# A change to a kernel

A Trainium2 kernel in Tile. Each change is traced through the code before it is run; then its result is given, and at the end why.

## The inputs

From the reference program:

~~~python
D_MODEL = 2048
BATCH = 1
SEQ = 256
DEPTH = 2
CHUNK = 64
LEFT_CHUNKS = 8
BAND = (LEFT_CHUNKS + 1) * CHUNK
MAX_REL = 128
N_MEM = 256
MIX_WIDTH = D_MODEL
A_WIDTH = MIX_WIDTH // 2
A_HEADS = 8
A_HEAD_DIM = A_WIDTH // A_HEADS
B_WIDTH = MIX_WIDTH // 4
B_HEADS = 4
B_DV = B_WIDTH // B_HEADS
B_DK = B_DV // 2
B_KEY_WIDTH = B_HEADS * B_DK
GATE_RANK = 16
GATE_TAU = 16.0
M_WIDTH = MIX_WIDTH // 4
M_HEADS = 4
M_HEAD_DIM = M_WIDTH // M_HEADS
IN_SPLITS = (A_WIDTH, A_WIDTH, A_WIDTH, A_WIDTH,
             B_KEY_WIDTH, B_KEY_WIDTH, B_WIDTH, B_WIDTH, GATE_RANK,
             M_WIDTH, M_WIDTH)
IN_WIDTH = sum(IN_SPLITS)
VALUE_SPLITS = (2, 6)
DEEPNORM_ALPHA = (2.0 * DEPTH) ** 0.25
DEEPNORM_BETA = (8.0 * DEPTH) ** -0.25
LN_EPS = 1e-5
RMS_EPS = 1e-6
NEG_INF = -1e30
kernel_name = "hybrid_chunk_attn_gla_mem_deepnorm"
_drawn_inputs = setup_inputs
def setup_inputs(seed: int = 0) -> dict:
    key = jax.random.key(seed)
    ks = jax.random.split(key, 12)
    f32 = jnp.float32
    x = jax.random.normal(ks[0], (BATCH, SEQ, D_MODEL), f32)
    mem = jax.random.normal(ks[1], (N_MEM, D_MODEL), f32)[None].repeat(BATCH, axis=0) \
        + 0.1 * jax.random.normal(ks[2], (BATCH, N_MEM, D_MODEL), f32)
    col_scale = jnp.concatenate([
        jnp.full((n,), DEEPNORM_BETA if i in VALUE_SPLITS else 1.0, f32) for i, n in enumerate(IN_SPLITS)])
    w_in = jax.random.normal(ks[3], (DEPTH, D_MODEL, IN_WIDTH), f32) * (D_MODEL ** -0.5) * col_scale
    a_rel_bias = 0.1 * jax.random.normal(ks[4], (DEPTH, A_HEADS, 2 * MAX_REL + 1), f32)
    b_gate_w = jax.random.normal(ks[5], (DEPTH, GATE_RANK, B_KEY_WIDTH), f32) * (GATE_RANK ** -0.5)
    b_gate_b = 0.1 * jax.random.normal(ks[6], (DEPTH, B_KEY_WIDTH), f32)
    b_norm_g = 1.0 + 0.02 * jax.random.normal(ks[7], (DEPTH, B_DV), f32)
    kv_scale = jnp.concatenate([jnp.ones((M_WIDTH,), f32), jnp.full((M_WIDTH,), DEEPNORM_BETA, f32)])
    w_mem_kv = jax.random.normal(ks[8], (DEPTH, D_MODEL, 2 * M_WIDTH), f32) * (D_MODEL ** -0.5) * kv_scale
    w_out = jax.random.normal(ks[9], (DEPTH, MIX_WIDTH, D_MODEL), f32) * (MIX_WIDTH ** -0.5) * DEEPNORM_BETA
    ln_g = 1.0 + 0.02 * jax.random.normal(ks[10], (DEPTH, D_MODEL), f32)
    ln_b = 0.02 * jax.random.normal(ks[11], (DEPTH, D_MODEL), f32)
    return {"x": x, "mem": mem, "w_in": w_in, "a_rel_bias": a_rel_bias, "b_gate_w": b_gate_w,
            "b_gate_b": b_gate_b, "b_norm_g": b_norm_g, "w_mem_kv": w_mem_kv, "w_out": w_out,
            "ln_g": ln_g, "ln_b": ln_b}
def setup_inputs(seed=0):
    import zlib
    import numpy as np
    out = dict(_drawn_inputs(seed))
    spreads = {}
    factors = {'mem': 7.456,
     'a_rel_bias': 8.0,
     'b_gate_w': 3.844,
     'b_gate_b': 8.0,
     'b_norm_g': 8.0,
     'w_mem_kv': 6.515}
    for name, (base, spread) in spreads.items():
        noise = np.random.default_rng([zlib.crc32(name.encode()), seed]).standard_normal(out[name].shape)
        drawn = base * np.exp(spread * noise) if base else spread * noise
        out[name] = __import__('jax').numpy.asarray(drawn.astype(out[name].dtype))
    for name, factor in factors.items():
        out[name] = (out[name] * factor).astype(out[name].dtype)
    return out
~~~

## The kernel

This version passes the check below. Parts that the changes do not touch are left out, as marked.

~~~python
import math
from contextlib import ExitStack
import concourse.bass as bass
import concourse.tile as tile
from concourse import mybir
from concourse._compat import with_exitstack
F32 = mybir.dt.float32
F32R = mybir.dt.float32r
I32 = mybir.dt.int32
U8 = mybir.dt.uint8
AF = mybir.ActivationFunctionType
ALU = mybir.AluOpType
AX = mybir.AxisListType
PE = mybir.EngineType.PE
DVE = mybir.EngineType.DVE
P = 128
D = 2048
T = 256
L = 2
CH = 64
NEG = -1e30
ALPHA = (2.0 * L) ** 0.25
LN_EPS = 1e-5
RMS_EPS = 1e-6
LEVELS = (32, 16, 8, 4, 2, 1)
WO_N = 4
G_MK, G_MV, G_BQK, G_AQ0, G_AK0, G_AQ1, G_AK1, G_MQ, G_BZ, G_AZ0, G_AZ1, G_MZ, G_WO = range(13)
AHEAD = 4000
# ... lines 29 to 35 left out
):
    nc = tc.nc
    pe, dve, act, pool, sp = nc.tensor, nc.vector, nc.scalar, nc.gpsimd, nc.sync
    ctx.enter_context(tc.manual_schedule(engines={PE, mybir.EngineType.SP, mybir.EngineType.Pool}))
    waiting, active, side, done, now, linear = [], [], [], set(), [0], []
    def tick(share=1.0):
        now[0] += share
        for e in [e for e in side if e[1] <= now[0]]:
            side.remove(e)
            after = next(e[0], None)
            if after is not None:
                side.append((e[0], now[0] + after))
            else:
                done.add(e[0])
        while True:
            while waiting and len(active) < (3 if all(g in done for g in linear) else 2):
                active.append((waiting.pop(0), 0))
            due = [e for e in active if e[1] <= now[0]]
            if not due:
                return
            active.remove(due[0])
            g = due[0][0]
            after = next(g, None)
            if after is not None:
                active.append((g, now[0] + after))
                return
            done.add(g)
    def finish(gens):
        while not all(g in done for g in gens):
            tick()
    def enter(name, bufs=1, **kw):
        return ctx.enter_context(tc.tile_pool(name=name, bufs=bufs, **kw))
# ... lines 68 to 71 left out
    hd = enter("hd", 1)
    tp = enter("tp", 3)
    sc = enter("sc", 8)
# ... lines 75 to 79 left out
    def nm(s):
        uid[0] += 1
        return f"{s}_{uid[0]}"
    def mm(o, l, r, start, stop):
        pe.matmul(o, l, r, start=start, stop=stop, skip_group_check=True)
    def bank():
        return psa.tile([P, 512], F32, name=nm("bk"), tag="bk")
    def scratch(shape, dtype=F32):
        return sc.tile(shape, dtype, name=nm("sc"), tag="sc")
    def small(shape, tag, bufs=1):
        return sm.tile(shape, F32, name=nm(tag), tag=tag, bufs=bufs)
    ident = cst.tile([P, P], F32, name="ident")
    lmask = cst.tile([P, 6, CH], U8, name="lmask")
    eps = cst.tile([P, 3], F32, name="eps")
    def operand():
        x = opp.tile([P, 4, 2, T], F32R, name=nm("x"), tag="x")
        return x[:, :, 0], x[:, :, 1], x.rearrange("p j h t -> p j (h t)")
    def placed_here(ins):
        return tc.keep_in_program_order(ins)
    def parts(hi, lo, src, keep=lambda ins: ins, behind=lambda ins: ins):
        behind(keep(act.copy(hi, src)))
        keep(dve.tensor_tensor(lo, src, hi.bitcast(F32), op=ALU.subtract))
    def load_quarter(src):
        with tc.high_priority(AHEAD):
            raw = wp.tile([P, 4, T], F32, name=nm("raw"), tag="raw")
            x = operand()
            sp.dma_start(raw, src)
            parts(x[0], x[1], raw)
        return x
    def piece(src, n, kp=2, home=None, behind=lambda ins: ins):
        with tc.high_priority(AHEAD):
            raw = wp.tile([P, kp, n], F32, name=nm("raw"), tag="raw")
            if home is None:
                hi, lo = (wp.tile([P, kp, n], F32R, name=nm(w), tag=w) for w in ("wh", "wl"))
# ... lines 114 to 132 left out
    def resident_quarter(q, src):
        with tc.high_priority(AHEAD):
            x = operand()
            sp.dma_start(early[:, q], src)
            parts(x[0], x[1], early[:, q])
        return x
    def first_pieces(p, x):
# ... lines 140 to 143 left out
        raws, his, los = ([wp.tile([P, 2, 512], dt, name=nm(n), tag=n) for _ in range(2)]
                          for n, dt in (("raw", F32), ("wh", F32R), ("wl", F32R)))
        def x_part(j):
            sp.dma_start(xraw[:, j], xsrc[:, j])
            if p == j.start == 0:
                dve.tensor_copy(x[0][:, j], xraw[:, j])
                dve.tensor_tensor(x[1][:, j], xraw[:, j], x[0][:, j].bitcast(F32), op=ALU.subtract)
            else:
                parts(x[0][:, j], x[1][:, j], xraw[:, j])
        def split(i, at):
            parts(his[i][at], los[i][at], raws[i][at])
        if p < 2:
# ... lines 156 to 181 left out
    def first_memory(mv, each):
        memq = []
        accv = psd.tile([P, 2, 512], F32, name=nm("acc"), tag="acc")
        acck = psd.tile([P, 2, 512], F32, name=nm("acc"), tag="acc")
        def values_of(p, w, *kk):
            if p == 0 and kk == (0,):
                (wh, wl), (xh, xl, _) = w, memq[0]
                for cs in (slice(0, 256), slice(256, 512)):
                    for i, (a, b) in enumerate(((xh, wh), (xl, wh), (xh, wl))):
                        for t in range(2):
                            mm(accv[:, t, cs], a[:, 0, t * P:(t + 1) * P], b[:, 0, cs], i == cs.start == 0, False)
                return
            as_piece([accv[:, t] for t in range(2)], memq, w, p * 2, kk)
        def keys_of(p, w, *kk):
            as_piece([acck[:, t] for t in range(2)], memq, w, p * 2, kk)
        late = None
        for p in range(8):
# ... lines 199 to 209 left out
            elif p > 1:
                if p == 7:
                    each(p)
                    parts(*mv, accv, placed_here)
                    keys_of(6, late, 0, 1)
                keys_of(p, k, 0, 1)
# ... lines 216 to 218 left out
    def as_products(o, t, xq, w, kt, kk, first=0):
        wh, wl = w
        xh, xl, _ = xq[kt // 4]
        j, ts = kt % 4, slice(t * P, (t + 1) * P)
        mm(o, xh[:, j, ts], wh[:, kk], kt == first, False)
        mm(o, xl[:, j, ts], wh[:, kk], False, False)
        mm(o, xh[:, j, ts], wl[:, kk], False, kt == 15)
    def as_piece(o, xq, w, kt0, kks=range(2)):
        wh, wl = w
        for low in range(2):
            for kk in kks:
                xh, xl, _ = xq[(kt0 + kk) // 4]
                j = (kt0 + kk) % 4
                for t in range(2):
                    ts = slice(t * P, (t + 1) * P)
                    if low:
                        mm(o[t], xh[:, j, ts], wl[:, kk], False, kt0 + kk == 15)
                    else:
                        mm(o[t], xh[:, j, ts], wh[:, kk], kt0 + kk == 0, False)
                        mm(o[t], xl[:, j, ts], wh[:, kk], False, False)
    def as_group(src, xq, n, kp=2, first=None, need={}, pinned=0):
        acc = psd.tile([P, 2, 512], F32, name=nm("acc"), tag="acc")
        for pc in range(16 // kp):
            if first is not None and pc % 2 == 0:
                xq.append(load_quarter(first[pc // 2]))
            finish(need.get(pc, ()))
            w = piece(src[pc], n, kp, None, placed_here if pc < pinned else lambda ins: ins)
            as_piece([acc[:, t, :n] for t in range(2)], xq, w, pc * kp, range(kp))
            tick(n / 512)
        return acc
    def rsqrt(dst, src, n, epsc):
        v = small([P, n], f"rs_v{n}")
        u = small([P, n], f"rs_u{n}")
        act.activation(u, src, AF.Sqrt, bias=eps[:, epsc:epsc + 1])
        dve.tensor_scalar(v, src, LN_EPS if epsc == 0 else RMS_EPS, -0.5, op0=ALU.add, op1=ALU.mult)
        dve.reciprocal(dst, u)
        dve.tensor_tensor(u, dst, dst, op=ALU.mult)
        dve.tensor_tensor(u, u, v, op=ALU.mult)
        dve.scalar_tensor_tensor(dst, u, 1.5, dst, op0=ALU.add, op1=ALU.mult)
    def gla_inputs(l):
        gw = sm.tile([P, 256], F32R, name=nm("gw"), tag="gw")
        raw = hd.tile([48, 256], F32, name=nm("gwraw"), tag="pairs0")
# ... lines 261 to 264 left out
        pool.memset(gw.bitcast(F32), 0.0)
        tc.keep_in_program_order(act.copy(gw[:48], raw))
        tc.keep_in_program_order(dve.tensor_tensor(gw[32:48], raw[32:], gw[32:48].bitcast(F32), op=ALU.subtract))
        sp.dma_start(gb, gate_b[l])
        sp.dma_start(ng, norm_g[l])
        return gw, gb, ng
    def gla(gw, gb, ng, gq, gk, lrT, dg, asv, ys):
        yraw = ys[0]
        gqf = gq.rearrange("p b t -> p (b t)")
        gkf = gk.rearrange("p b t -> p (b t)")
        pairs = [hd.tile([P, 4, CH], F32, name=nm("pairs"), tag=f"pairs{par}") for par in range(2)]
        def products(kl, ql, pb):
            for t in range(2):
                for b in range(2):
                    for half in range(2):
                        for par in range(2):
                            rs = slice(par * 64, par * 64 + 64)
                            c0 = b * T + t * P + half * CH
                            mm(pb[par][half * CH:(half + 1) * CH, (t * 2 + b) * CH:(t * 2 + b + 1) * CH],
                               kl[rs, c0:c0 + CH], ql[rs, c0:c0 + CH], True, True)
        def keep(lev, pb):
            for par in range(2):
                pv = pb[par].rearrange("p (g c) -> p g c", c=CH)
                dve.copy_predicated(pairs[par], lmask[:, lev].unsqueeze(1).to_broadcast([P, 4, CH]), pv)
        eye = scratch([P, CH])
        dve.tensor_tensor(eye, ident[:, :CH], ident[:, CH:], op=ALU.add)
        for par in range(2):
            own = dg.rearrange("p (g r) -> p r g", r=2)[:, par]
            dve.scalar_tensor_tensor(pairs[par], own.unsqueeze(2).to_broadcast([P, 4, CH]), 0.125,
                                     eye.unsqueeze(1).to_broadcast([P, 4, CH]), op0=ALU.mult, op1=ALU.mult)
        yield 4
        pl = bank()
        for b in range(2):
            mm(pl[:, b * T:(b + 1) * T].rearrange("p (t a j) -> p t a j", t=2, j=32), gw[:, b * P:(b + 1) * P],
               lrT.rearrange("p a (t j) -> p t a j", t=2), True, True)
        xx = scratch([P, 512])
        for b in range(2):
            act.activation(xx[:, b * T:(b + 1) * T], pl[:, b * T:(b + 1) * T], AF.Identity, bias=gb[:, b:b + 1])
        na = scratch([P, 512])
        dve.scalar_tensor_tensor(na, xx, -1.0, xx, op0=ALU.mult, op1=ALU.min)
        act.activation(na, na, AF.Exp)
        act.activation(na, na, AF.Ln, bias=1.0)
        dve.scalar_tensor_tensor(xx, xx, 0.0, na, op0=ALU.min, op1=ALU.subtract)
        b_ = hd.tile([P, 512], F32, name=nm("b"), tag="gb_")
        reset = scratch([P, 512])
        pool.memset(reset, 1.0)
        pool.memset(reset.rearrange("p (g c) -> p g c", c=CH)[:, :, 0:1], 0.0)
        dve.tensor_tensor_scan(b_, reset, xx, 0.0, op0=ALU.mult, op1=ALU.add)
        bc = b_.rearrange("p (g c) -> p g c", c=CH)
        def decayed(s, home=None):
            kl, ql = (scratch([P, 512]) for _ in range(2)) if home is None else home
            bm = b_.rearrange("p (g c) -> p g c", c=2 * s)
            dve.tensor_tensor(ql.rearrange("p (g c) -> p g c", c=2 * s), bm,
                              bm[:, :, s - 1:s].to_broadcast([P, 512 // (2 * s), 2 * s]), op=ALU.subtract)
            act.activation(ql, ql, AF.Abs)
            act.activation(ql, ql, AF.Exp, scale=-1.0 / 16)
            dve.tensor_tensor(kl, gkf, ql, op=ALU.mult)
            dve.tensor_tensor(ql, gqf, ql, op=ALU.mult)
            return kl, ql
# ... lines 324 to 328 left out
        yield 1
        eb = scratch([P, 512])
        act.activation(eb, b_, AF.Exp, scale=1.0 / 16)
        elast = small([P, 8], "elast")
        dve.tensor_copy(elast, eb.rearrange("p (g c) -> p g c", c=CH)[:, :, CH - 1])
        qe = hd.tile([P, 512], F32, name=nm("qe"), tag="qe")
        dve.tensor_tensor(qe, gqf, eb, op=ALU.mult)
        kd = scratch([P, 512])
        dve.tensor_tensor(kd.rearrange("p (g c) -> p g c", c=CH),
                          bc[:, :, CH - 1:CH].to_broadcast([P, 8, CH]), bc, op=ALU.subtract)
        act.activation(kd, kd, AF.Exp, scale=1.0 / 16)
        dve.tensor_tensor(kd, gkf, kd, op=ALU.mult)
        kdT = hd.tile([P, 4, P], F32, name=nm("kdT"), tag="st")
        turned(P, (kdT, kd), order="p b (j g) -> p g b j")
# ... lines 343 to 345 left out
        def neighbours():
            work = scratch([P, 512])
            e, sums, back, near = (work[:, i:i + n] for i, n in ((0, 256), (256, 16), (272, 16), (288, 8)))
            prod, blocks = scratch([P, 512]), scratch([P, 512])
            q2, k2, b2, p2 = (x.rearrange("p (i two) -> p i two", two=2) for x in (gqf, gkf, b_, prod))
            dve.tensor_tensor(e, b2[:, :, 1], b2[:, :, 0], op=ALU.subtract)
# ... lines 352 to 355 left out
            dve.transpose(blocks.rearrange("p (g j) -> p g j", j=32), prod.rearrange("p (g j) -> p g j", j=32))
            dve.tensor_reduce(sums.rearrange("p (h g) -> p g h", h=4), blocks.rearrange("p (g h i) -> p g h i", h=4, i=32), AX.X, ALU.add)
            home = drm.tile([P, 16], F32, name=nm("home"), tag="home16")
            pool.dma_start(home, sums)
            near = near.rearrange("p (r c) -> p r c", r=2)
            def reads():
                for h in range(4):
                    pool.dma_start(back[h * 32:(h + 1) * 32].rearrange("p (d g) -> p d g", d=4),
                                   home[:, h * 4:h * 4 + 4].rearrange("(d j) g -> j d g", d=4))
                yield 2
                parts_of = back.rearrange("p (r i b t) -> p i r b t", r=2, i=2, b=2)
                dve.tensor_tensor(near.rearrange("p r (t b) -> p r b t", t=2), parts_of[:, 0], parts_of[:, 1], op=ALU.add)
            side.append((reads(), now[0] + 2))
            return near
        def levels(which):
            pb = [[bank() for _ in range(2)] for _ in which[::2]]
            halves = [[p[:, i % 2 * 256:i % 2 * 256 + 256] for p in pb[i // 2]] for i in range(len(which))]
            for lev, half in zip(which, halves):
                products(*decay[lev], half)
            return halves
# ... lines 376 to 385 left out
        for t in range(2):
            for b in range(2):
                for half in range(2 - t):
                    rs = slice(half * 64, half * 64 + 64)
                    for par in range(2):
                        h, g = 2 * b + par, b * 2 + t
                        mm(kv[half][par * 64:par * 64 + 64, (t * 2 + b) * P:(t * 2 + b + 1) * P],
                           kdT[rs, par * 2:par * 2 + 2].rearrange("p a (j g) -> p g (a j)", g=4)[:, g],
                           asv[rs, t, 16 + h * P:16 + (h + 1) * P], True, True)
        keep(4, halves[0])
        for par in range(2):
            dve.copy_predicated(pairs[par], lmask[:, 5].unsqueeze(1).to_broadcast([P, 4, CH]),
                                near[:, par].unsqueeze(2).to_broadcast([P, 4, CH]))
        st = hd.tile([P, 3, 2, P], F32, name=nm("st"), tag="st")
        for c in range(3):
            t = c // 2
            src = kv[c % 2].rearrange("p (g c) -> p g c", c=P)[:, t * 2:t * 2 + 2]
            if c == 0:
                dve.tensor_copy(st[:, 0], src)
            else:
                for b in range(2):
                    dve.scalar_tensor_tensor(st[:, c, b], st[:, c - 1, b], elast[:, b * 4 + c:b * 4 + c + 1],
                                             src[:, b], op0=ALU.mult, op1=ALU.add)
        yield 4
        on = [yraw[:, 2 * par:2 * par + 2].rearrange("p c (g d) -> p (c g) d", d=P) for par in range(2)]
        ms = small([P, 8], "ms")
        sq = scratch([P, P])
        po = [bank() for _ in range(2)]
        far = [bank() for _ in range(2)]
        at = [slice(i * CH, (i + 1) * CH) for i in range(2)]
        for t in range(2):
            for b in range(2):
                g = t * 2 + b
                for half in range(2):
                    for par in range(2):
                        h = 2 * b + par
                        mm(po[half][at[par], g * P:(g + 1) * P], pairs[par][at[half], g],
                           asv[at[half], t, 16 + h * P:16 + (h + 1) * P], g == 0, False)
        for odd, even in ((1, 2), (3, None)):
            for b in range(2):
                for c in (odd, even):
                    if c is not None:
                        for par in range(2):
                            g = (c // 2) * 2 + b
                            half = c % 2
                            o = (po[half] if half == par else far[par])[at[half], g * P:(g + 1) * P]
                            first = half != par and b == 0 and c < 3
                            if g == c == 3:
                                o, first = far[par][:CH, :P], par == 0
                            mm(o, qe[at[par], b * T + c * CH:b * T + (c + 1) * CH], st[at[par], c - 1, b], first, True)
        for par in range(2):
            for half in range(2):
                act.copy(on[par][at[half]], po[half][at[par]].rearrange("p (g c) -> p g c", c=P))
            half = 1 - par
            gs = slice(0, 3) if half else slice(2, 4)
            for r, o in ((on[par][at[half], gs], far[par][at[half]].rearrange("p (g c) -> p g c", c=P)[:, gs]),
                         (on[par][CH:, 3], far[par][:CH, :P])):
                dve.tensor_tensor(r, r, o, op=ALU.add)
            for g in range(4):
                act.activation(sq, on[par][:, g], AF.Square, scale=1.0 / math.sqrt(P),
# ... lines 446 to 451 left out
    def gla_gate(acc, yraw):
        accv = acc.rearrange("p t (b r d) -> p r t b d", b=2, r=2)
        for par in range(2):
            sz = scratch([P, 2, 2, P])
            act.activation(sz, accv[:, par], AF.Silu)
            on = yraw[:, 2 * par:2 * par + 2].rearrange("p t (b d) -> p t b d", d=P)
            dve.tensor_tensor(on, on, sz, op=ALU.mult)
    def gla_turned(yraw, ng, y):
        yT = []
        for par in range(2):
            yT.append(hd.tile([P, 4, P], F32, name=nm("yT"), tag=("gq", "gk")[par]))
            turned(P, (yT[par], yraw[:, 2 * par:2 * par + 2].rearrange("p t d -> p (t d)")))
            yield 2 + 8 * par
        for par in range(2):
            for t in range(2):
                for b in range(2):
                    hi, lo = (x.rearrange("p k (t a j) -> p k t a j", t=2, j=32)[:, b * 2 + par, t] for x in y[:2])
                    src = yT[par].rearrange("p a (t b j) -> p t b a j", t=2, j=32)[:, t, b]
                    placed_here(act.activation(hi, src, AF.Copy, scale=ng[:, 0:1]))
                    placed_here(dve.scalar_tensor_tensor(lo, src, ng[:, 0:1], hi.bitcast(F32), op0=ALU.mult, op1=ALU.subtract))
            yield 1
    def gated(zT, yraw, heads, y):
        while not all(h in done for h in heads):
            yield 1
        for j in range(0, 4, 2):
            gz = scratch([P, 2, T])
            for t in range(2):
                z, o, r = (zT[:, t].rearrange("p a (k j) -> p k a j", j=32)[:, j:j + 2],
                           *(x[:, :, t * P:(t + 1) * P].rearrange("p k (a j) -> p k a j", j=32) for x in (gz, yraw[:, j:j + 2])))
                placed_here(dve.tensor_tensor(o, z, r, op=ALU.mult))
            parts(y[0][:, j:j + 2], y[1][:, j:j + 2], gz, placed_here)
    def placed(raw, place):
        if place is not None:
            for t in range(2):
                place(raw[:, t].rearrange("p a (g j) -> p g a j", j=32),
                      lambda x: x[:, :, t * P:(t + 1) * P].rearrange("p g (a j) -> p g a j", j=32))
        return
        yield
    def turned(n, *todo, order="p b (g j) -> p g b j"):
        homes = []
        for _, src in todo:
            blocks = scratch([P, 4, n])
            dve.transpose(blocks.rearrange(order, j=32), src.rearrange("p (g b j) -> p g b j", b=4, j=32))
            homes.append(drm.tile([P, 4, n], F32, name=nm("home"), tag=f"home{n}"))
            pool.dma_start(homes[-1], blocks)
        def reads():
            for (dst, _), home in zip(todo, homes):
                for b in range(4):
                    pool.dma_start(dst[b * 32:(b + 1) * 32], home[:, b].rearrange("(a i) n -> i a n", a=4))
            return
            yield
        side.append((reads(), now[0] + 2))
    SCALE = P ** -0.5
    def a_head(h, load_bias, bias, q, k, asv, y):
        pb = bank()
        pv = pb.rearrange("p (a j) -> p a j", j=32)
        mm(pv[:, 0:4], q[:, 0:128], k[:, 0:4], True, True)
        mm(pv[:, 4:12], q[:, 128:256], k, True, True)
        s = scratch([P, 384])
        dve.scalar_tensor_tensor(s, pb[:, :384], SCALE, bias[h], op0=ALU.mult, op1=ALU.add)
        mx = small([P, 2], "mx", 4)
        zs = small([P, 2], "zs", 4)
        own = (slice(0, 128), slice(128, 384))
        for t in range(2):
            dve.tensor_reduce(mx[:, t:t + 1], s[:, own[t]], AX.X, ALU.max, negate=True)
        for t in range(2):
            act.activation(s[:, own[t]], s[:, own[t]], AF.Exp, bias=mx[:, t:t + 1], accum_out=zs[:, t:t + 1])
        dve.reciprocal(zs, zs)
        for t in range(2):
            dve.tensor_scalar(s[:, own[t]], s[:, own[t]], zs[:, t:t + 1], None, op0=ALU.mult)
        pT = tp.tile([P, 4, 96], F32, name=nm("pT"), tag="pT")
        turned(96, (pT, s))
        v0 = 528 + h * P
        pv = pT.rearrange("p a (g j) -> p g a j", j=32)
        made = []
        def split():
            for n, src in ((256, pv[:, 0:2]), (P, asv[:, 0, v0:v0 + P])):
                both = hd.tile([P, 2 * n], F32R, name=nm("sc"), tag=(("gq", "gk") if n == 256 else ("pairs0", "pairs1"))[h % 2])
                made.append((both[:, :n], both[:, n:]))
                hi, lo = (x.rearrange("p (t a j) -> p t a j", t=2, j=32) if n == 256 else x for x in made[-1])
                parts(hi, lo, src, placed_here)
            return
            yield
        three = h in (0, 1, 7)
        if three:
            side.append((split(), now[0] + (7 if h else 9)))
        yield 9
        if h < 4:
            load_bias(h + 4)
        po = bank()
        if three:
            while not made:
                yield 1
            (ph, pl), (vh, vl) = made
            mm(po[:, :256], vh, ph, True, False)
            mm(po[:, :256], vl, ph, False, False)
            mm(po[:, :256], vh, pl, False, False)
        else:
            mm(po[:, :256].rearrange("p (t a j) -> p t a j", t=2, j=32), asv[:, 0, v0:v0 + P], pv[:, 0:2], True, False)
        mm(po[:, P:256].rearrange("p (a j) -> p a j", j=32), asv[:, 1, v0:v0 + P], pv[:, 2], False, True)
        act.copy(y, po[:, :256])
        yield 2
    def m_head(h, q, mk, mv, y, laid):
        while not all(g in done for g in laid):
            yield 1
        pb = bank()
        for t in range(2):
            o = pb[:, t * 256:(t + 1) * 256]
            qh, ql = (x[:, h, t * P:(t + 1) * P] for x in q)
            kh, kl = (x[:, h] for x in mk)
            mm(o, qh, kh, True, False)
            mm(o, ql, kh, False, False)
            mm(o, qh, kl, False, True)
        mx = small([P, 2], "mx", 4)
        zs = small([P, 2], "zs", 4)
        dve.tensor_reduce(mx, pb.rearrange("p (t m) -> p t m", t=2), AX.X, ALU.max, negate=True)
        dve.tensor_scalar(mx, mx, SCALE, None, op0=ALU.mult)
        s = scratch([P, 2, 256])
        for t in range(2):
            act.activation(s[:, t], pb[:, t * 256:(t + 1) * 256], AF.Exp, bias=mx[:, t:t + 1], scale=SCALE, accum_out=zs[:, t:t + 1])
        dve.reciprocal(zs, zs)
        for t in range(2):
            dve.tensor_scalar(s[:, t], s[:, t], zs[:, t:t + 1], None, op0=ALU.mult)
        pT = hd.tile([P, 4, 128], F32, name=nm("pT"), tag="qe" if h % 2 else "gb_")
        turned(128, (pT, s.rearrange("p t m -> p (t m)")))
        yield 10
        ph, pl = scratch([P, 2, 256], F32R), scratch([P, 2, 256], F32R)
        for t in range(2):
            parts(*(x.rearrange("p m (t a j) -> p t m a j", t=2, j=32)[:, t] for x in (ph, pl)),
                  pT.rearrange("p a (t m j) -> p t m a j", t=2, j=32)[:, t], placed_here)
        yield 2
        po = bank()
        for m in range(2):
            vh, vl = (x[:, m, h * P:(h + 1) * P] for x in mv)
            mm(po[:, 0:256], vh, ph[:, m], m == 0, False)
            mm(po[:, 0:256], vl, ph[:, m], False, False)
            mm(po[:, 0:256], vh, pl[:, m], False, m == 1)
        act.copy(y, po[:, :256])
        yield 2
    def landed(x, xT, q, gT):
        hi, lo, _ = x
        xv = xT.rearrange("p t a (k j) -> p k t a j", j=32)
        for j in range(0, 4, 2):
            y = scratch([P, 2, T])
            for jj in range(2):
                kt = q * 4 + j + jj
                src, g, b = xv[:, j + jj], gT[:, kt:kt + 1], gT[:, 16 + kt:17 + kt]
                o = y[:, jj].rearrange("p (t a j) -> p t a j", t=2, j=32)
                if jj == 0:
                    placed_here(act.activation(o, src, AF.Identity, bias=b, scale=g))
                else:
                    placed_here(dve.tensor_scalar(o, src, g, b, op0=ALU.mult, op1=ALU.add))
            parts(hi[:, j:j + 2], lo[:, j:j + 2], y, placed_here)
            yield 1
    def transposed(xq, gbT):
        raw, gT = gbT
        pt = bank()
        pe.transpose(pt[:, :P], raw, ident)
        dve.tensor_copy(gT, pt[:, :32])
        for q in range(1):
            x = operand()
            hi, lo, _ = x
            xq.append(x)
            for j in range(0, 4, 2):
                pt = bank()
                y = scratch([P, 2, T])
                for jj in range(2):
                    kt = q * 4 + j + jj
                    for t in range(2):
                        pe.transpose(pt[:, jj * T + t * P:jj * T + (t + 1) * P], res[:, t, kt * P:(kt + 1) * P], ident)
                with tc.high_priority(AHEAD // 4):
                    for jj in range(2):
                        kt = q * 4 + j + jj
                        src, g, b = pt[:, jj * T:(jj + 1) * T], gT[:, kt:kt + 1], gT[:, 16 + kt:17 + kt]
                        if jj == 0:
                            act.activation(y[:, jj], src, AF.Identity, bias=b, scale=g)
                        else:
                            dve.tensor_scalar(y[:, jj], src, g, b, op0=ALU.mult, op1=ALU.add)
                    parts(hi[:, j:j + 2], lo[:, j:j + 2], y)
                yield 1
    def restored(gb):
        for n in range(WO_N):
            for t in range(2):
                r = res[:, t, columns(n)]
                tc.keep_in_program_order(dve.tensor_tensor(r, r, gb[n][0], op=ALU.mult))
                dve.tensor_tensor(r, r, gb[n][1], op=ALU.add)
                yield 2
    def columns(n):
        return slice(n * 512, (n + 1) * 512)
    def wo_pieces(l, n):
        if n < 3:
            return [w512[l, G_WO + n, pc] for pc in range(8)]
        return [[w256[l, i, pc // 2][:, pc % 2 * 512:pc % 2 * 512 + 512] for i in range(2)] for pc in range(8)]
    def add_residual(n, t, acc, stats, halves=2):
        r = res[:, t, columns(n)]
        dve.scalar_tensor_tensor(r, r, ALPHA, acc, op0=ALU.mult, op1=ALU.add)
        for i in range(halves):
            dve.bn_stats(stats[:, t, 2 * n + i], r[:, i * 256:(i + 1) * 256])
    def norm_between(stats):
# ... lines 651 to 657 left out
        for n in range(WO_N):
            for t in range(2):
# ... lines 660 to 662 left out
                else:
                    dve.tensor_scalar(r, r, rstd[:, t:t + 1], nmr[:, t:t + 1], op0=ALU.mult, op1=ALU.add)
    def norm_columns(l):
        raw = hd.tile([P, P], F32, name=nm("gbrow"), tag="pairs0")
        pool.memset(raw, 0.0)
        for i, src in enumerate((ln_g, ln_b)):
            pool.dma_start(raw[i * 16:i * 16 + 16], src[l].rearrange("(k p) -> k p", p=P))
        return raw, hd.tile([P, 32], F32, name=nm("gbT"), tag="pairs1")
    def norm_rows(l, rows):
        for i in range(2):
            cs = slice(i * 1024, (i + 1) * 1024)
            raw, hi, lo, both = (hd.tile([P, 1024], F32R if j else F32, name=nm("gbrow"), tag="qk", bufs=4)
# ... lines 675 to 677 left out
            yield 4
            parts(hi[:2], lo[:2], raw[:2], placed_here)
            yield 1
            for at in (0, 4):
                pool.dma_start(both[at:at + 2], hi[:2])
                pool.dma_start(both[at + 2:at + 4], lo[:2])
            rows.append(both)
    def norm_last(accs, rest, stats, gb, rows, more):
        n = WO_N - 1
        mvt, rstd = [], []
        nparts = hd.tile([P, P], F32R, name="nparts", tag="qe")
        nt = sm.tile([P, 2, 4], F32R, name="nt1", tag="nt1")
# ... lines 690 to 693 left out
        def centred(i, t, c0=0, c1=512):
            r = res[:, t, i * 512 + c0:i * 512 + c1]
            dve.scalar_tensor_tensor(r, r, mvt[t][:, 0:1], gb[i][0][:, c0:c1], op0=ALU.subtract, op1=ALU.mult)
        def scales(t, meanwhile):
            dve.bn_aggr(mvt[t], stats[:, t])
            u, v = small([P, 1], f"rs_u{t}"), small([P, 1], f"rs_v{t}")
            act.activation(u, mvt[t][:, 1:2], AF.Sqrt, bias=eps[:, 0:1])
            dve.tensor_scalar(v, mvt[t][:, 1:2], LN_EPS, -0.5, op0=ALU.add, op1=ALU.mult)
            meanwhile()
            dve.reciprocal(rstd[t], u)
            dve.scalar_tensor_tensor(u, rstd[t], v, rstd[t], op0=ALU.mult, op1=ALU.mult)
            dve.scalar_tensor_tensor(rstd[t], u, 1.5, rstd[t], op0=ALU.add, op1=ALU.mult)
        def scales_and_rows():
            t = 1
            dve.bn_aggr(mvt[t], stats[:, t])
            both = small([P, 4], "rs_u1")
            half, quarter, v, r = (both[:, i:i + 1] for i in range(4))
            act.activation(half, mvt[t][:, 1:2], AF.Sqrt, bias=eps[:, 2:3], scale=0.25)
            dve.tensor_scalar(quarter, mvt[t][:, 1:2], LN_EPS, 0.25, op0=ALU.add, op1=ALU.mult)
            dve.tensor_scalar(v, mvt[t][:, 1:2], LN_EPS, -0.0625, op0=ALU.add, op1=ALU.mult)
            mean = mvt[t][:, 0:1].to_broadcast([P, 2])
            dve.tensor_scalar(nt[:, 0, 0:4:2], mean, -1.0, None, op0=ALU.mult)
            dve.scalar_tensor_tensor(nt[:, 1, 0:4:2], mean, -1.0, nt[:, 0, 0:4:2].bitcast(F32), op0=ALU.mult, op1=ALU.subtract)
            dve.reciprocal(r, half)
            hi = nt[:, 0, 1:4:2]
            dve.scalar_tensor_tensor(hi, quarter.to_broadcast([P, 2]), r, half.to_broadcast([P, 2]), op0=ALU.mult, op1=ALU.add)
            dve.scalar_tensor_tensor(std, quarter, r, half, op0=ALU.mult, op1=ALU.add)
            dve.scalar_tensor_tensor(v, r, v, r, op0=ALU.mult, op1=ALU.mult)
            dve.tensor_tensor(nt[:, 1, 1:4:2], std.to_broadcast([P, 2]), hi.bitcast(F32), op=ALU.subtract)
            dve.scalar_tensor_tensor(rstd[t], v, 0.75, r, op0=ALU.add, op1=ALU.mult)
        def offsets(i, o):
            mm(o, nparts[:8], rows[i // 2][:8, i % 2 * 512:i % 2 * 512 + 512], False, True)
        def store(t, cs, queue=sp):
            queue.dma_start(out[t * P:(t + 1) * P, cs], res[:, t, cs])
        def result(i, t, c0=0, c1=512, queue=sp):
            cs = slice(i * 512 + c0, i * 512 + c1)
            r = res[:, t, cs]
            dve.scalar_tensor_tensor(r, r, rstd[t], gb[i][1][:, c0:c1], op0=ALU.mult, op1=ALU.add)
            store(t, cs, queue)
        with tc.manual_schedule(engines={DVE, mybir.EngineType.Activation}):
# ... lines 734 to 739 left out
            with tc.high_priority(AHEAD):
# ... lines 741 to 743 left out
                o = [psd.tile([P, 2, 512], F32, name=nm("acc"), tag="acc")[:, 0], bank(), bank()]
                for i in (1, 2, 0):
                    mm(o[i], ident, res[:, 1, columns(i)], True, False)
                r = res[:, 1, n * 512 + 256:n * 512 + 512]
                dve.tensor_tensor(r, r, rest, op=ALU.add)
                dve.bn_stats(stats[:, 1, 2 * n + 1], r)
                scales_and_rows()
                pt = bank()
                pe.transpose(pt[:8, :P], nt.rearrange("p a b -> p (a b)").bitcast(F32), ident)
                act.copy(nparts[:8], pt[:8, :P])
                centred(n, 1, 0, 256)
                result(n, 1, 0, 256)
# ... lines 756 to 767 left out
    for _ in range(9):
        mm(idle[:, :P], zeros, zeros, True, True)
    res = per.tile([P, 2, D], F32, name="res")
    early = res.rearrange("p t d -> p (t d)").rearrange("p (q j t) -> p q j t", q=4, t=T)
# ... lines 772 to 774 left out
    for l in range(L):
        def halves(g):
            return [[w512[l, g, h * 4 + pc // 2][:, pc % 2 * 512:pc % 2 * 512 + 512] for h in range(2)] for pc in range(8)]
        def staged(g, x, raw, place, later=9):
            return laid_out(as_group(halves(g), x, 512), raw, place, later)
        def laid_out(acc, raw, place, later=9):
            raw = raw.rearrange("p (t a) n -> p t a n", t=2) if raw.shape[2] == P else raw.rearrange("p (t a) (b n) -> p t (a b) n", t=2, n=P)
            turned(P, *((raw[:, t], acc[:, t]) for t in range(2)))
            gen = placed(raw, place)
            side.append((gen, now[0] + (6 if place is None else later)))
            return [gen]
        mk = [per.tile([P, 4, T], F32R, name=nm("mk"), tag=f"mk{i}") for i in range(2)]
        mv = [per.tile([P, 2, 512], F32R, name=nm("mv"), tag=f"mv{i}") for i in range(2)]
        xq = []
        if l == 0:
            def each(p):
                if p in (2, 4, 6, 7):
                    xq.append(resident_quarter(len(xq), xT[len(xq)]))
            raw = hd.tile([P, 4, T], F32, name=nm("qk"), tag="qk", bufs=4)
            laid_out(first_memory(mv, each), raw, lambda src, at: parts(at(mk[0]), at(mk[1]), src, placed_here))
        else:
            memq = []
            parts(*mv, as_group(w512[l, G_MV], memq, 512, 2, memT))
            gens = [transposed(xq, gbT), restored(gb)]
            waiting.append(gens[0])
            def rest():
                for q, xT in turns.items():
                    xq.append(operand())
                    yield from landed(xq[q], xT, q, gbT[1])
            side.append((rest(), now[0] + 6))
            raw = hd.tile([P, 4, T], F32, name=nm("qk"), tag="qk", bufs=4)
            mkey = staged(G_MK, memq, raw, lambda src, at: parts(at(mk[0]), at(mk[1]), src, placed_here), 12)
            finish(gens[:1])
        gq = hd.tile([P, 2, T], F32, name=nm("gq"), tag="gq")
        gk = hd.tile([P, 2, T], F32, name=nm("gk"), tag="gk")
        raw = hd.tile([P, 4, T], F32, name=nm("qk"), tag="qk", bufs=4)
        def place(src, at):
            placed_here(act.mul(at(gq), src[:, :2], 0.125))
            placed_here(dve.tensor_copy(at(gk), src[:, 2:]))
        acc = as_group(halves(G_BQK), xq, 512, pinned=0 if l else 1)
        early_gens = laid_out(acc, raw, place)
        qk = scratch([P, 2, 256])
        dve.tensor_copy(qk, acc[:, :, 256:])
        dve.tensor_tensor(qk, acc[:, :, :256], qk, op=ALU.mult)
        dg = small([P, 8], "ms")
        dve.tensor_reduce(dg, qk.rearrange("p t (h d) -> p (t h) d", d=64), AX.X, ALU.add)
        if l > 0:
            waiting.append(gens[1])
        gp = gla_inputs(l)
        if l == 0:
            sp.dma_start(ident, ident_d)
            lm = wp.tile([P, 6, CH], I32, name="lm", tag="raw")
            sp.dma_start(lm, lmask_d)
            dve.tensor_copy(lmask, lm)
        asv = per.tile([P, 2, 1552], F32, name=nm("asv"), tag="asv")
        def values(c0, n):
            src = [[w388[l, j, pc].rearrange("p (k n) -> p k n", k=2)[:, :, max(c0 - j * 388, 0):min(c0 + n - j * 388, 388)]
                    for j in range(c0 // 388, (c0 + n - 1) // 388 + 1)] for pc in range(8)]
            acc = as_group(src, xq, n)
            act.copy(asv[:, :, c0:c0 + n], acc[:, :, :n])
        lr = hd.tile([P, 2, P], F32R, name=nm("lr"), tag="qe")
        pool.memset(lr.bitcast(F32), 0.0)
        values(0, 512)
        for i in (0, 32):
            act.copy(lr[:, :, i:i + 16], asv[:, :, :16])
        dve.tensor_tensor(lr[:, :, 16:32], asv[:, :, :16], lr[:, :, :16].bitcast(F32), op=ALU.subtract)
        lrT = sm.tile([P, 4, 64], F32R, name=nm("lrT"), tag="lrT")
        pool.memset(lrT[64:].bitcast(F32), 0.0)
        blocks = scratch([P, 2, 64])
        dve.transpose(blocks.rearrange("p b (t j) -> p t b j", j=32), lr[:, :, :64].bitcast(F32).rearrange("p t (b j) -> p t b j", j=32))
        home = drm.tile([P, 2, 64], F32, name=nm("home"), tag="home64")
        pool.dma_start(home, blocks)
        def gate_reads(lrT=lrT, home=home):
            for b in range(2):
                pool.dma_start(lrT[b * 32:(b + 1) * 32].bitcast(F32), home[:, b].rearrange("(a i) n -> i a n", a=4))
            return
            yield
        side.append((gate_reads(), now[0] + 1))
        values(512, 264)
        def load_res(i):
            if l == 0:
                sp.dma_start(res[:, :, columns(i)], xn.rearrange("(t p) d -> p t d", p=P)[:, :, columns(i)])
        bias = {}
        def load_bias(h):
            bias[h] = hd.tile([P, 384], F32, name=nm("bias"), tag="bias", bufs=4)
            sp.dma_start(bias[h], relw[l, h])
# ... lines 861 to 864 left out
        yraw = [per.tile([P, 4, T], F32, name=nm("yr"), tag=f"yr{i}") for i in range(4)]
        finish(early_gens)
        gens = [[gla(*gp, gq, gk, lrT, dg, asv, yraw)]]
        waiting.extend(gens[0])
        linear[:] = gens[0]
        def staged_queries():
            q = []
            def place(src, at):
                if not q:
                    q.extend(hd.tile([P, 4, T], F32R, name=nm("mq"), tag="qk", bufs=4) for _ in range(2))
                parts(at(q[0]), at(q[1]), src, placed_here)
            return q, staged(G_MQ, xq, yraw[3], place)
        for half in range(2):
            q, k = (hd.tile([P, 4, T], F32, name=nm("qk"), tag="qk", bufs=4) for _ in range(2))
            laid = staged(G_AQ0 if half == 0 else G_AQ1, xq, yraw[3], lambda src, at, q=q: placed_here(act.copy(at(q), src)))
            load_res(half * 2)
            if half == 0:
# ... lines 882 to 892 left out
            kv = k.rearrange("p x y -> p (x y)").rearrange("p (ta g j) -> p g ta j", g=4, j=32)
            gens.append([a_head(half * 4 + h, load_bias, bias, q[:, h], kv[:, h], asv, yraw[1 + half][:, h]) for h in range(4)])
            waiting.extend(gens[-1])
        gens.append([m_head(h, mq[0], mk, mv, yraw[3][:, h], mq[1]) for h in range(4)])
# ... lines 897 to 901 left out
        gens[0] = [gla_turned(yraw[0], gp[2], yq[0])]
        side.append((gens[0][0], now[0]))
        need = {}
        for i, g in ((1, G_AZ0), (2, G_AZ1), (3, G_MZ)):
            acc = as_group(halves(g), xq, 512)
            yq.append(operand())
            zT = hd.tile([P, 2, 4, P], F32, name=nm("zT"), tag="qk", bufs=4)
            sz = [scratch([P, 512]) for _ in range(2)]
            for t in range(2):
                act.activation(sz[t], acc[:, t], AF.Silu)
            turned(P, *((zT[:, t], sz[t]) for t in range(2)))
            need[i * 2] = [gated(zT, yraw[i], gens[i], yq[i])]
            side.extend((x, now[0] + 10) for x in need[i * 2])
        finish(gens[0])
        last = l == L - 1
        stats = small([P, 2, 2 * WO_N, 6], "stats")
        gb = []
        def load_norm(n):
            for dst, src in zip(gb[n], (ln_g, ln_b)):
                pool.dma_start(dst, src[l:l + 1, columns(n)].to_broadcast([P, 512]))
        rows = []
        if last:
            side.append((norm_rows(l, rows), now[0] + 10))
        for n in range(WO_N):
            if last:
# ... lines 927 to 929 left out
            if last and n == WO_N - 1:
                accs = [psd.tile([P, 2, 512], F32, name=nm("acc"), tag="acc")[:, 0], bank()]
                rest = bank()[:, :256]
                both = [operand()[2].rearrange("p (h k) n -> p h k n", h=2),
                        per.tile([P, 2, 2, 512], F32R, name=nm("late"), tag="asv")]
                homes = {pc: (x[:, 0], x[:, 1]) for pc, x in zip((2, 3), both)}
                for i, pc in enumerate((4, 5)):
                    homes[pc] = [per.tile([P, 2, 512], F32R, name=nm("late"), tag=f"yr{2 * i + k}") for k in range(2)]
                ws = [piece(src[pc], 512, 2, homes.get(pc)) for pc in range(8)]
                def products(o, t, kts, cs=slice(0, 512), first=0):
                    for kt in kts:
                        as_products(o, t, yq, [w[:, :, cs] for w in ws[kt // 2]], kt, kt % 2, first)
                products(accs[0], 0, range(16))
                def more(i):
                    if i == 0:
                        products(accs[1], 1, range(12))
                        products(accs[1][:, :256], 1, range(12, 16), slice(0, 256))
                    else:
                        products(rest, 1, range(12, 16), slice(256, 512), 12)
# ... lines 949 to 952 left out
            accs = {n: psd.tile([P, 2, 512], F32, name=nm("acc"), tag="acc") for n in ((0, 1) if n == 1 else (n,))}
# ... lines 954 to 965 left out
        if not last:
            for n in range(WO_N):
                both = per.tile([P, 2, 512], F32, name=nm("gb"), tag=f"yr{n}")
# ... lines 969 to 973 left out
            for q in range(1, 4):
                turns[q] = hd.tile([P, 2, 4, P], F32, name=nm("xT"), tag="qk", bufs=4)
# ... lines 976 to 981 left out
    def kmajor(a):
        return np.ascontiguousarray(a.T.reshape(4, 4, P, T).transpose(0, 2, 1, 3))
    def pack(w):
        n = w.shape[1]
        return w.reshape(8, 2, P, n).transpose(0, 2, 1, 3).reshape(8, P, 2 * n)
    def halves(w):
        return w.reshape(4, 4, P, 2, 256).transpose(3, 0, 2, 1, 4).reshape(8, P, 1024)
# ... lines 989 to 1033 left out
def kernel(**inputs):
# ... lines 1035 to 1038 left out
    args = [
        nc.dram_tensor(n, a.shape, mybir.dt.from_np(a.dtype), kind="ExternalInput").ap()
        for n, a in arrays.items()
    ]
    args.append(nc.dram_tensor("out", (T, D), F32, kind="ExternalOutput").ap())
# ... lines 1044 to 1048 left out
~~~

## The check

Each version is built for the chip and then run in the instruction-level simulator with its race detector on. The run must end, and the outputs must be finite and agree with the reference within bounds. A version can fail by a data race, a semaphore race, a deadlock, NaN or inf, wrong values, a read of memory that it has not written, or a refusal by the build. The simulator fills memory that was never written with NaN and refuses most reads of bytes that still belong to an earlier tile. Tile gives a tile its slot at its first write; tiles of one tag take their slots in the order in which the code first writes them, while other ready work may be reordered; a deadlock over slots is found when the kernel is built.

## Change 1, to the kernel above

~~~diff
--- before.py
+++ after.py
@@ -525,31 +525,33 @@
         pv = pT.rearrange("p a (g j) -> p g a j", j=32)
         made = []
         def split():
-            for n, src in ((256, pv[:, 0:2]), (P, asv[:, 0, v0:v0 + P])):
-                both = hd.tile([P, 2 * n], F32R, name=nm("sc"), tag=(("gq", "gk") if n == 256 else ("pairs0", "pairs1"))[h % 2])
-                made.append((both[:, :n], both[:, n:]))
+            if len(homes) == 1:
+                both = hd.tile([P, 768], F32R, name=nm("sc"), tag=homes[0])
+                both = both[:, :512], both[:, 512:]
+            else:
+                both = [hd.tile([P, 2 * n], F32R, name=nm("sc"), tag=home) for n, home in zip((256, P), homes)]
+            for n, x, src in zip((256, P), both, (pv[:, 0:2], asv[:, 0, v0:v0 + P])):
+                made.append((x[:, :n], x[:, n:]))
                 hi, lo = (x.rearrange("p (t a j) -> p t a j", t=2, j=32) if n == 256 else x for x in made[-1])
+                if n == 256:
+                    made[-1] = x
                 parts(hi, lo, src, placed_here)
             return
             yield
-        three = h in (0, 1, 7)
-        if three:
-            side.append((split(), now[0] + (7 if h else 9)))
-        yield 9
+        homes = (("gq", "pairs0"), ("gk", "pairs1"), ("st",), ("gb_", "pairs0"),
+                 ("qe", "pairs1"), ("st",), ("gb_", "pairs0"), ("gk", "pairs1"))[h]
+        side.append((split(), now[0] + (7 if h else 9)))
+        yield 11 if 2 <= h < 7 else 9
         if h < 4:
             load_bias(h + 4)
         po = bank()
-        if three:
-            while not made:
-                yield 1
-            (ph, pl), (vh, vl) = made
-            mm(po[:, :256], vh, ph, True, False)
-            mm(po[:, :256], vl, ph, False, False)
-            mm(po[:, :256], vh, pl, False, False)
-        else:
-            mm(po[:, :256].rearrange("p (t a j) -> p t a j", t=2, j=32), asv[:, 0, v0:v0 + P], pv[:, 0:2], True, False)
+        while not made:
+            yield 1
+        both, (vh, vl) = made
+        mm(po, vh, both, True, False)
+        mm(po[:, :256], vl, both[:, :256], False, False)
         mm(po[:, P:256].rearrange("p (a j) -> p a j", j=32), asv[:, 1, v0:v0 + P], pv[:, 2], False, True)
-        act.copy(y, po[:, :256])
+        dve.tensor_tensor(y, po[:, :256], po[:, 256:], op=ALU.add)
         yield 2
     def m_head(h, q, mk, mv, y, laid):
         while not all(g in done for g in laid):
@@ -575,18 +577,17 @@
         pT = hd.tile([P, 4, 128], F32, name=nm("pT"), tag="qe" if h % 2 else "gb_")
         turned(128, (pT, s.rearrange("p t m -> p (t m)")))
         yield 10
-        ph, pl = scratch([P, 2, 256], F32R), scratch([P, 2, 256], F32R)
-        for t in range(2):
-            parts(*(x.rearrange("p m (t a j) -> p t m a j", t=2, j=32)[:, t] for x in (ph, pl)),
-                  pT.rearrange("p a (t m j) -> p t m a j", t=2, j=32)[:, t], placed_here)
+        both = [scratch([P, 512], F32R) for _ in range(2)]
+        for m in range(2):
+            parts(*(both[m][:, i * 256:(i + 1) * 256].rearrange("p (t a j) -> p t a j", t=2, j=32) for i in range(2)),
+                  pT.rearrange("p a (t m j) -> p m t a j", t=2, j=32)[:, m], placed_here)
         yield 2
         po = bank()
         for m in range(2):
             vh, vl = (x[:, m, h * P:(h + 1) * P] for x in mv)
-            mm(po[:, 0:256], vh, ph[:, m], m == 0, False)
-            mm(po[:, 0:256], vl, ph[:, m], False, False)
-            mm(po[:, 0:256], vh, pl[:, m], False, m == 1)
-        act.copy(y, po[:, :256])
+            mm(po, vh, both[m], m == 0, False)
+            mm(po[:, :256], vl, both[m][:, :256], False, m == 1)
+        dve.tensor_tensor(y, po[:, :256], po[:, 256:], op=ALU.add)
         yield 2
     def landed(x, xT, q, gT):
         hi, lo, _ = x
~~~

### Trace

1. The hunks, in order.
- `split()`: takes its `hd` tags from `homes`. One tag gives a single [P,768] F32R tile cut at 512; two tags give [P,512] and [P,256]. `made[0]` becomes the whole 512-wide tile.
- `three` goes away, so every head splits. `homes` has eight entries over `gq`, `gk`, `pairs0`, `pairs1`, `st`, `gb_`, `qe`. The yield is 11 for heads 2 to 6 and 9 otherwise.
- Products of `a_head`: one 512-wide matmul, one 256-wide, then the old t=1 matmul; the evacuation becomes a VectorE add of the two halves of bank `po`.
- `m_head` split: two [P,512] scratches, one per m, each hi then lo.
- `m_head` products: four matmuls, and the same kind of evacuation.

2. Names in `split`. `homes` is assigned after `def split()` but before the side generator is ever advanced, so the closure sees it. `turned` has its own local `homes`. For h=2, `homes` is `("st",)`: `both` is [P,768], then the pair [:, :512] and [:, 512:]. In the loop's first trip n=256, x is 512 wide, and `made.append((x[:, :n], x[:, n:]))`. The `x` inside the generator expression is local to it, so `made[-1] = x` stores the 512-wide operand. In the second trip n=128, x is 256 wide, and hi and lo are 128 each. `both, (vh, vl) = made` unpacks correctly. For h=0 there are two tags and `zip` yields the same shapes.

3. Could the consumer see half of `made`? `split` runs to its end within one `next`, since its `yield` stands after `return`. Either `made` is empty or it has both entries, and `while not made: yield 1` holds the head until then.

4. Sizes of the tags. `st` held [P,4,P] (512 fp32) and [P,3,2,P] (768 fp32), so 768 F32R is the same 3072 bytes. `gb_` and `qe` hold [P,512]; `gq` and `gk` hold [P,2,256], also 512. `pairs0` and `pairs1` hold [P,4,64], 256. No slot grows.

5. Can the tags close a slot cycle? `gla` uses `st` twice, for `kdT` and for `st`, and both are read by PE in program order. The danger would be head 2's tile coming between those two writes, with its matmul behind gla's. `gla` is in `waiting` from before the staging of G_AQ0 and its key group, each of which ticks eight times at n/512 = 1. Heads are appended only after that staging. While `gla` is not done, two generators may be active, so heads 0 and 1 precede head 2 on the one remaining place, each with at least 9+2 ticks. Gla's printed yields are 4, 1 and 4 plus some in omitted lines, so it should be well past its `st` writes when head 2's split comes 7 ticks after its start.

6. The other reuse. Head 3 takes `gb_`, head 4 `qe`, head 5 `st`, head 6 `gb_` again, head 7 `gk` and `pairs1`. Head 6 follows head 3 by three places in `waiting`; its split is 7 ticks after its own start, while head 3's matmul is 11 after its start. Up to three heads may be active, so head 6 starts only after head 3 leaves (`yield 2` follows the matmuls). Head 5 against head 2 is the same pattern. The `m_head` tiles tagged `gb_` and `qe` come when heads 6 and 7 leave or run: m_head 0 writes `pT` (`gb_`) through `turned`, whose reads come at least two ticks later. If m_head 0 starts while head 6 is active, head 6's split could follow m_head 0's write only if m_head 0 started at least five ticks before head 6's split, but it is behind head 6 in `waiting` and needs a freed place. A reversal would still leave a consumer that does not depend on the other tile ahead of it unless an order kept on some engine opposes it. Timing here depends on omitted lines in part, so a small risk stays.

7. Accumulation in `a_head`. `mm(po, vh, both, True, False)` starts over the whole 2 KiB bank: columns 0:256 get vh·ph and 256:512 get vh·pl. Then vl·ph adds to 0:256 and the t=1 product adds to 128:256. Every column that is read has been written, and N=512 fp32 is exactly one bank. The mixture of F32R and F32 matmuls in one bank was already in heads 0, 1 and 7.

8. `m_head`. `pT` as "p a (t m j) -> p m t a j" indexed by m gives p t a j = 2·4·32 = 256 elements; `both[m]` hi is viewed as p (t a j), the same column order as the former `ph[:, m]`. Matmuls: m=0 starts; vl·hi into :256; m=1 adds both. All three product terms are kept, with vh·pl in the upper half. Four scratches in rotation become the same number of bytes: two tiles of 2 KiB as before.

9. The evacuation: `dve.tensor_tensor(y, po[:, :256], po[:, 256:], op=ALU.add)`. `po` comes from `bank()`, which allocates `psa.tile([P, 512], F32, ...)`. Is `psa` PSUM? Its pool line is omitted, but `mm(po, ...)` writes it, and TensorE writes only PSUM. Both tensor inputs are therefore in PSUM, and in one bank. The Trainium skill's PSUM page allows a VectorE instruction at most one tensor input from PSUM; the second of two is read as zeros on trn2. The exceptions named there are pointer scalars and the match pairs, and this is an ordinary `tensor_tensor`.

10. Does other code do this legally? In the main loop, `dve.tensor_copy(qk, acc[:, :, 256:])` first moves one half to SBUF, then `dve.tensor_tensor(qk, acc[:, :, :256], qk, op=ALU.mult)` reads one PSUM input. The `far` add takes `r` from SBUF, and `add_residual` takes `res` from SBUF. No printed line takes two tensors from PSUM, so this is a new operand form at both places, on all heads of both layers.

11. What follows from that operand? If the builder enforces the operand rule, it stops at tracing a_head 0. If it does not and the simulator follows the chip, the upper half counts as zero, so vh·pl is lost and `y` carries only the rounding of p to F32R, a finite error whose weight depends on unprinted bounds. If neither models the rule, the sum is right and the rest of the trace supports a pass.

12. Weighing. Slot order is a modest risk; indices, shapes and accumulation close. The two-PSUM-input add is certain on every schedule and is met first when the kernel is built. The forecast is a refusal of that operand by the build, with lost low products as the next possibility.

Verdict before the run: the build refuses it (chance of passing: 30 in 100).

### Result

The version was refused by the build.

~~~text
AssertionError: tensor_tensor: in0 and in1 cannot both be in PSUM; an instruction reads at most one non-scalar input from PSUM (copy one to SBUF first)
  line 780, in staged: return laid_out(as_group(halves(g), x, 512), raw, place, later)
  line 247, in as_group: tick(n / 512)
  line 58, in tick: after = next(g, None)
  line 554, in a_head: dve.tensor_tensor(y, po[:, :256], po[:, 256:], op=ALU.add)
~~~

## Trying a fix

Step 9 found this: the message's in0 and in1 are `po[:, :256]` and `po[:, 256:]` in the add at line 554 of `a_head`. The repair must stage one half in SBUF. The identical add in `m_head`, not yet reached, needs the same cure.

~~~diff
--- before.py
+++ after.py
@@ -552,5 +552,6 @@
         mm(po[:, :256], vl, both[:, :256], False, False)
         mm(po[:, P:256].rearrange("p (a j) -> p a j", j=32), asv[:, 1, v0:v0 + P], pv[:, 2], False, True)
-        dve.tensor_tensor(y, po[:, :256], po[:, 256:], op=ALU.add)
+        act.copy(y, po[:, :256])
+        dve.tensor_tensor(y, y, po[:, 256:], op=ALU.add)
         yield 2
     def m_head(h, q, mk, mv, y, laid):
@@ -588,5 +589,6 @@
             mm(po, vh, both[m], m == 0, False)
             mm(po[:, :256], vl, both[m][:, :256], False, m == 1)
-        dve.tensor_tensor(y, po[:, :256], po[:, 256:], op=ALU.add)
+        act.copy(y, po[:, :256])
+        dve.tensor_tensor(y, y, po[:, 256:], op=ALU.add)
         yield 2
     def landed(x, xT, q, gT):
~~~

Each add now reads `y` from SBUF and only `po[:, 256:]` from PSUM, and both halves still reach `y`. No tile or tag is added, and the copy and add depend on each other through `y`. The remaining risk is a slot cycle that the refusal hid: head 6 and the first `m_head` share `gb_`, and their splits are kept in program order. That depends on tick counts in part left out, so a pass is likely but not certain. Chance of passing: 75 in 100.

The patched version deadlocked.

~~~text
DeadlockException: Deadlock detected!
Tile sc_591_3263 (needed by I-3265, InstTensorCopy from kernel.py::100) is waiting for a slot of tag 'gk' of pool 'hd' (bufs=1); all of that tag's slots are held by yT_522_2921.
Tile wh_629_3450 (needed by I-3454, InstTensorCopy from kernel.py::100) is waiting for a slot of tag 'wh' of pool 'wp' (bufs=4); all of that tag's slots are held by wh_610_3337, wh_613_3356, wh_620_3399, wh_625_3424.
Tile raw_666_3597 (needed by I-3600, InstDMACopy from kernel.py::130) is waiting for a slot of tag 'raw' of pool 'wp' (bufs=4); all of that tag's slots are held by raw_628_3449, raw_632_3475, raw_642_3516, raw_652_3557.
Tile x_557_3084 (needed by I-3377, InstTensorCopy from kernel.py::100) is waiting for a slot of tag 'x' of pool 'opp' (bufs=5); all of that tag's slots are held by x_29_269, x_43_354, x_503_2836, x_57_427, x_64_459.
[cut]
~~~

### A second try, on top of the first

The operand refusal is gone, and a slot deadlock that it hid now shows; the message is cut. `sc_591_3263` waits for `gk`, held by `yT_522_2921`. In `homes`, only heads 1 and 7 use `gk`; with the second `yT` of `gla_turned` alive, this is likely head 7. Its split is kept in program order, and so are the last readers of that `yT`, so a split placed before them waits for their release while they wait behind it. The change keeps heads 2 to 6 for 11 ticks, not 9, and so moves head 7 later. Head 7 needs a tag free of `yT`. `st` fits: 768 words, next used before by head 5, whose split is placed first and whose products precede head 7's on PE.

~~~diff
--- before.py
+++ after.py
@@ -540,5 +540,5 @@
             yield
         homes = (("gq", "pairs0"), ("gk", "pairs1"), ("st",), ("gb_", "pairs0"),
-                 ("qe", "pairs1"), ("st",), ("gb_", "pairs0"), ("gk", "pairs1"))[h]
+                 ("qe", "pairs1"), ("st",), ("gb_", "pairs0"), ("st",))[h]
         side.append((split(), now[0] + (7 if h else 9)))
         yield 11 if 2 <= h < 7 else 9
~~~

Head 7 no longer meets `yT`, and `st` already holds 768 words, so no space is added. Its split may wait for head 5's products, but those need only splits placed earlier, and no printed line writes `st` again before the next layer's `gla`. The sharing of `gb_` between head 6 and the first `m_head` stays, as does whatever the cut part of the message held. The odds favour a pass, with some doubt. Chance of passing: 77 in 100.

The patched version passed the check.

The pass confirms the staging of `po[:, :256]` in `y` and head 7's move to `st`, which cures both faults for the check; nothing was run on a chip. It gives up head 7's `gk` and `pairs1`. That head 7 was the blocked head is borne out by the pass, since only its tags changed between the last two versions. That the wait of 11 moved it later is inferred from tick counts in part left out. The second try also rests on the left-out lines for the claim that nothing else takes `st` in between; only the pass supports that. The first try named the sharing of `gb_` as the remaining risk, but the fault that the refusal hid was on `gk`. The sharing of `gb_` between head 6 and `m_head` 0 stays, and the check passes with it.

## Why change 1 failed

The first rule is the builder's: a VectorE instruction takes at most one tensor input from PSUM. The Trainium skill's PSUM page gives the same limit. Before the change every product of a head accumulated in `po[:, :256]` on TensorE, so the evacuation `act.copy(y, po[:, :256])` had a single PSUM input.

The second rule concerns slots. With one buffer for a tag, a new tile waits until the last use of the earlier one. If that last use is kept in program order behind the new tile's first write on the same engine, neither can run. Before the change head 7 used `gk` as well, so the tag itself was not new; what protected it was that the readers of `yT` in `gla_turned` were not kept in program order behind its split. The longer wait of heads 2 to 6 is the likely disturbance. With `st` that order no longer matters, because `yT` uses only `gq` and `gk`.

On a chip. The build refuses this version, so no program exists and nothing reaches a chip.

The trace in hindsight. Step 9 decided the refusal: it found both inputs in one `po` bank and named the one-input rule; step 10 showed that the operand form was new. The result settles step 11's doubt whether the builder enforces the rule.

The slot risk that step 12 calls modest was real. Steps 4 to 6 weigh `gk` without the `yT` tiles of `gla_turned`, on which the second fault turned, and look at `m_head` instead. Step 6 also says m_head 0 must start "at least five ticks before head 6's split"; `turned` sets the reads that first write `pT` at `now[0] + 2`, so about two ticks are enough, and "five" is false. Step 8 says "Four scratches in rotation become the same number of bytes", then "two tiles of 2 KiB as before"; the code had two scratches before and after, so "Four" is false. The patched version keeps seven of the eight `homes` entries and the waits of 11, so these pass in the check once head 7 uses `st`.

To carry over. When a change splits an accumulation into two column ranges of a PSUM bank and adds them during evacuation, check that the add, like any ordinary VectorE instruction, has no more than one tensor input from PSUM. When a change lengthens a wait or otherwise moves a tile's first write in program order, check again the tiles that share a single-buffer tag, against all code that writes that tag.
